# A change to a kernel

A Trainium2 kernel in raw Bass. Each change is traced through the code before it is run; then its result is given, and at the end why.

## The inputs

From the reference program:

~~~python
D_MODEL = 1024
BATCH = 1
SEQ = 512
DEPTH = 2
DEC_BATCH = 8
DEC_SEQ = 1
PAST_LEN = 4096
PAGE_SIZE = 128
ML_HEADS = 4
ML_DH = 128
ML_W = ML_HEADS * ML_DH
GLA_HEADS = 4
GLA_DK = 64
GLA_DV = 128
GLA_KW = GLA_HEADS * GLA_DK
GLA_VW = GLA_HEADS * GLA_DV
GLA_RANK = 16
GLA_TAU = 16.0
POOL_GROUPS = 4
POOL_GDIM = 128
POOL_W = POOL_GROUPS * POOL_GDIM
POOL_WINDOWS = (2, 4, 8, 16)
POOL_BUF = 15
N_BRANCH = 3
CHUNK = 64
D_FF = 2816
N_EXPERTS = 8
TOP_K = 2
D_FF_EXPERT = 1408
N_DENSE = (DEPTH + 1) // 2
N_MOE = DEPTH // 2
EPS = 1e-6
NEG = -1e30
IN_SPLITS = (ML_W, ML_W, ML_W, ML_HEADS, ML_HEADS, ML_W,
             GLA_KW, GLA_KW, GLA_VW, GLA_RANK, GLA_VW,
             POOL_W, N_BRANCH * D_MODEL)
D_IN = sum(IN_SPLITS)
kernel_name = 'hybrid_mlstm_gla_pool_decoder_step'
~~~

The reference program's inputs, by name, type and shape:

~~~text
x_prompt: float32 [1, 512, 1024]
x_sample: float32 [8, 1, 1024]
state_mlstm_C: float32 [2, 8, 4, 128, 128]
state_mlstm_n: float32 [2, 8, 4, 128]
state_mlstm_m: float32 [2, 8, 4]
state_gla_S: float32 [2, 8, 4, 64, 128]
state_pool_buf: float32 [2, 8, 15, 512]
norm1_g: float32 [2, 1024]
w_in: float32 [2, 1024, 7192]
mlstm_if_bias: float32 [2, 2, 4]
mlstm_norm_g: float32 [2, 512]
gla_gate_w: float32 [2, 16, 256]
gla_gate_b: float32 [2, 256]
gla_norm_g: float32 [2, 512]
pool_w: float32 [2, 4, 128, 128]
pool_scale: float32 [2, 512]
w_branch: float32 [2, 3, 512, 1024]
w_out: float32 [2, 1024, 1024]
norm2_g: float32 [2, 1024]
ffn_wg: float32 [1, 1024, 2816]
ffn_wu: float32 [1, 1024, 2816]
ffn_wd: float32 [1, 2816, 1024]
router_w: float32 [1, 1024, 8]
moe_wg: float32 [1, 8, 1024, 1408]
moe_wu: float32 [1, 8, 1024, 1408]
moe_wd: float32 [1, 8, 1408, 1024]
final_norm_g: float32 [1024]
~~~

## The kernel

This version passes the check below. Parts that the changes do not touch are left out, as marked.

~~~python
from contextlib import ExitStack
import numpy as np
import concourse.bass as bass
from concourse import mybir
F32 = mybir.dt.float32
F32R = mybir.dt.float32r
ALU = mybir.AluOpType
ACT = mybir.ActivationFunctionType
AX = mybir.AxisListType
P = 128
DEPTH = 2
D = 1024
KT = D // P
NP_TOK, NS_TOK = 512, 8
T = NP_TOK + NS_TOK
HALF = T // 2
TT = NP_TOK // P
H = 4
# ... lines 19 to 22 left out
E = 8
# ... lines 24 to 33 left out
Z_SMALL, Z_GK, Z_GQ, Z_GV, Z_Q, Z_K, Z_V, Z_PU, Z_MO = 0, 1, 3, 5, 9, 13, 17, 21, 25
# ... lines 35 to 42 left out
S_JOB = 3 * FE_TILES
# ... lines 44 to 49 left out
O_MIX = O_OUT + KT
O_DOWN = 2 * F_TILES
O_FFN = O_DOWN + KT
O_LAYER1 = O_MIX + O_FFN
# ... lines 54 to 62 left out
C_ID, C_ONE, C_NEG, C_KEEP, C_SEL, C_INV, C_IOTA = 0, 128, 256, 384, 512, 1024, 1088
# ... lines 64 to 67 left out
class Steps:
    def __init__(self, sem, **phases):
        self.sem, self.end, n = sem, {}, 0
        for name, k in phases.items():
            n += k
            self.end[name] = n
        self.total = n
    def after(self, name, rep=0):
        return rep * self.total + self.end[name]
# ... lines 77 to 80 left out
    before = sum(place(m) == place(n) for m in range(n + 1))
    a_turn = range(MOE0, MOE0 + S_JOB) if n >= MOE0 else range(FF_TURN)
    return 16 * before + j * (16 * sum(place(m) == place(n) for m in a_turn))
def turn(n):
# ... lines 85 to 95 left out
def decoder(nc, slabs, x_in, vectors, if_bias, gate_w, pool_w, consts, ml_m0, ml_n0, ml_C0,
            gla_S0, pool_in, pool_old, y_out, C_p, C_s, n_p, n_s, m_p, m_s, S_p, S_s, pool_u,
            pool_keep, gates_kept):
    ctx = ExitStack()
    def sb(name, shape, dt=F32, where=ctx):
        return where.enter_context(nc.sbuf_tensor(name, shape, dt))
    def sem(name):
# ... lines 103 to 108 stand in the diff
    raw = sb("raw", [P, RAW, KT, P])
    w_hi = sb("w_hi", [P, SPL, KT, P], F32R)
    w_lo = sb("w_lo", [P, SPL, KT, P], F32R)
    con = sb("con", [P, N_CONST])
    vec = sb("vec", [P, DEPTH, N_VEC])
    ifb = sb("ifb", [H, DEPTH, 2])
    sq = sb("sq", [P, 2, T])
    rs = sb("rs", [P, 2, T])
    ident = con[:, C_ID:C_ID + P]
    ones = con[:, C_ONE:C_ONE + P]
    neg_mask = con[:, C_NEG:C_NEG + P]
    keep_mask = con[:, C_KEEP:C_KEEP + P]
    select = con[0:H, C_SEL:C_SEL + H * P].rearrange("k (r c) -> k r c", c=P)
# ... lines 122 to 128 left out
    br = sb("br", [P, 12, T], where=mix)
    gla_in = ExitStack()
    gq = sb("gq", [P, 2, T], where=gla_in)
    gk = sb("gk", [P, 2, T], where=gla_in)
    gv = sb("gv", [P, H, T], where=gla_in)
# ... lines 134 to 148 left out
    w3 = sb("w3", [H, 3, NS_TOK], where=early)
    w3b = sb("w3b", [P, H, 3 * NS_TOK], where=early)
    w3t = sb("w3t", [NS_TOK, 3, H], where=early)
# ... lines 152 to 154 left out
    ea = sb("ea", [P, 2, NS_TOK], where=early)
    gla_mem, gla_a, gla_b, gla_c = ExitStack(), ExitStack(), ExitStack(), ExitStack()
    qz = sb("qz", [P, H, T], where=gla_mem)
# ... lines 158 to 161 left out
    S = sb("S", [P, 2, P], where=gla_a)
# ... lines 163 to 165 left out
    gla_i.close()
    dec = sb("dec", [P, 2, T], where=gla_b)
    gla_b.close()
# ... lines 169 to 180 stand in the diff
    kt = sb("kt", [P, TT, P], where=ml_mem)
    vt = sb("vt", [P, TT, P], where=ml_mem)
    wgt = sb("wgt", [P, TT, NP_TOK], where=ml_mem)
    dm = sb("dm", [P, TT, P], where=ml_mem)
    den = sb("den", [P, NP_TOK], where=ml_mem)
    den2 = sb("den2", [P, NP_TOK], where=ml_mem)
    vw = sb("vw", [P, TT, P], where=ml_mem)
    wcol = sb("wcol", [P, TT], where=ml_mem)
    C_t = sb("C_t", [P, H, P], where=ml_mem)
    n_row = sb("n_row", [1, H * P], where=ml_mem)
# ... lines 191 to 206 stand in the diff
    br_lo = sb("br_lo", [P, 12, T], F32R, where=late)
    mixed = sb("mixed", [P, KT, T], where=late)
    gs = sb("gs", [P, GATE_PLACES, T], where=late)
# ... lines 210 to 276 left out
    small_scaled, gate_scaled = sem("small_scaled"), sem("gate_scaled")
    gain_diag_ready, gain_row_ps, gain_row_ready = sem("gain_diag"), sem("gain_row_ps"), sem("gain_row")
    small_copied = sem("small_copied")
# ... lines 280 to 300 stand in the diff
        pool_phases[f"mm{gi}"] = 1
        pool_phases[f"y{gi}"] = 1
    po = Steps(sem("pool"), **pool_phases)
# ... lines 304 to 310 left out
    rt = Steps(sem("routing"), logits=1, turn=1, lt=2, cmp=2, tie=1, rank=1, sum=1, picks=3, mask=1,
               counted=1, pass1=1, pass2=1, pass3=1, ends=1, first=1, base=1, slot=1, prod=1, sumslot=1,
               index=1, past=1, expert=1, tables=3)
    wt = Steps(sem("shares"), norm=1, mx=1, sub=1, exp=1, tot=1, rtot=1, prob=1, mine=1, p2=1, two=1, rtwo=1,
# ... lines 315 to 333 left out
    def evac(o, j=0):
        return emptied[o % 2], j * FF_TILES + (o // 2 + 1)
# ... lines 336 to 342 left out
        at = N_GATES * l + k
# ... lines 344 to 381 left out
        return ((po.sem, po.after("y3", l)), (st_S, 16 * (l + 1)), (st_Ss, 32 * (l + 1)),
                (st_C, 16 * H * (l + 1)), (st_nm, 48 * (l + 1)), (st_Cs, 16 * H * (l + 1)),
                (st_ns, 16 * (l + 1)))
    @block.sync
    def _(sp):
        sp.dma_start(vec[:], vectors).then_inc(vectors_in, 16)
        def load(n):
# ... lines 389 to 392 left out
            if 0 <= i < N_GATES:
                sp.wait_ge(*evac(l * O_LAYER1 + Z_MO + i))
                sp.dma_start(gates_kept[l, i], sq[:, i % 2]).then_inc(gate_stored[i % 2], 16)
        turns_from = S_MIX + 2 * FF_REST
        for i in range(2):
            half = slice(i * KT // 2, (i + 1) * KT // 2)
            sp.dma_start(x[:, half], x_in[:, half]).then_inc(x_in_half[i], 16)
# ... lines 400 to 413 left out
        with sp.Fori(0, passes_sp) as j:
            own = sp.value_load(jt[:, bass.ds(j, 1)], min_val=0, max_val=(E - 1) * S_JOB)
            after = sp.value_load(jt[:, bass.ds(j + 1, 1)], min_val=0, max_val=(E - 1) * S_JOB)
            for i in range(RAW, S_JOB + RAW):
# ... lines 418 to 420 left out
                sp.dma_start(raw[:, place(n)],
                             slabs[bass.ds(first, 1)].rearrange("o p k c -> p (o k) c")).then_inc(
# ... lines 423 to 430 left out
    def _(pool):
        steps = [0]
        def step(ins):
            ins.then_inc(po.sem, 1)
            steps[0] += 1
            pool.wait_ge(po.sem, steps[0])
        def pool_average(l, gi):
            w, tt_op = WINDOWS[gi], nc.gpsimd.tensor_tensor
            src, shift = br[:, 8 + gi, 0:NP_TOK], 1
            for level in range(gi + 1):
                to = pa[:, level % 2]
# ... lines 442 to 444 left out
            if gi > 0:
                pool.wait_ge(po.sem, po.after(f"mm{gi - 1}", l))
# ... lines 447 to 449 left out
            half = w // 2
# ... lines 451 to 457 left out
            pool.wait_ge(po.sem, po.after(f"y{gi}", l))
        for l in range(DEPTH):
            if l > 0:
                pool.wait_ge(*evac(O_LAYER1 - 1))
                pool.wait_ge(*evac(O_LAYER1 - 2))
            else:
# ... lines 464 to 482 stand in the diff
            pool.wait_ge(pool_loaded, 32 * (l + 1))
            steps[0] = po.total * l
            step(nc.gpsimd.tensor_copy(ext[:, :, :, POOL_BUF], br[:, 8:12, NP_TOK:T]))
# ... lines 486 to 490 left out
            pool.dma_start(n_p[l], n_row[:]).then_inc(st_nm, 16)
            pool.dma_start(m_p[l], row_b[:, NP_TOK - 1:NP_TOK]).then_inc(st_nm, 16)
            pool.dma_start(m_s[l], m_new[:]).then_inc(st_nm, 16)
# ... lines 494 to 511 stand in the diff
                pool.wait_ge(s, n)
            for k in range(N_GATES):
                if k >= GATE_PLACES:
# ... lines 515 to 517 left out
                    else:
                        pool.wait_ge(*evac(l * O_LAYER1 + branch_out(before)))
# ... lines 520 to 522 left out
            if l == 0:
                for k in range(N_GATES - 2, N_GATES):
                    pool.wait_ge(*evac(branch_out(k)))
                nc.gpsimd.memset(zeros[:], 0.0).then_inc(zeros_ready, 1)
                pool.wait_ge(zeros_ready, 1)
                pool.dma_start(slots.rearrange("s d -> (s d)").rearrange("(p n c) -> p n c", p=P, c=ZEROS),
                               zeros[:].unsqueeze(1).to_broadcast([P, 25, ZEROS])).then_inc(
                                   slots_zeroed, 16)
                pool.wait_ge(slots_zeroed, 16)
        def load_rows(first):
            pool.dma_start(rows_in[:], slots[bass.ds(first, P)]).then_inc(rows_loaded, 16)
            for b in range(4):
                pool.dma_start(rest_in[REST * b:REST * (b + 1)],
                               slots[bass.ds(first + P, REST), D // 4 * b:D // 4 * (b + 1)]).then_inc(
# ... lines 537 to 550 left out
        def store_y(j):
            pool.wait_ge(y_main, j + 2)
            pool.dma_start(slots[bass.ds(j * CAP, P)], yt[:, 0]).then_inc(y_stored, 16)
            pool.wait_ge(y_added, j + 2)
            pool.dma_start(slots[bass.ds(j * CAP + P, REST)], yt[0:REST, 1]).then_inc(y_stored, 16)
# ... lines 556 to 579 left out
    def _(act):
        def split_hi(n, j=0):
            act.wait_ge(arrived[place(n)], arrivals(n, j))
            if n >= SPL:
                act.wait_ge(slab_done, j * turn(n) + (n - SPL + 1))
            nc.scalar.activation(w_hi[:, n % SPL], raw[:, place(n)], ACT.Copy).then_inc(hi_ready, 1)
# ... lines 586 to 602 left out
        def inputs(l, nb, ob):
            for i in range(Z_Q):
# ... lines 605 to 607 left out
                if i == 0:
# ... lines 609 to 612 left out
                    nc.scalar.activation(row_i[:], row_i[:], ACT.Identity,
                                         bias=ifb[:, l, 0:1]).then_inc(rows.sem, 1)
                    nc.scalar.activation(row_f[:], row_f[:], ACT.Identity,
                                         bias=ifb[:, l, 1:2]).then_inc(rows.sem, 1)
        def gla(l):
# ... lines 618 to 624 left out
            act.wait_ge(rows.sem, rows.after("abs", l))
            nc.scalar.activation(row_M[:], row_M[:], ACT.Exp, scale=-1.0).then_inc(rows.sem, 1)
# ... lines 627 to 629 left out
            act.wait_ge(rows.sem, rows.after("exp", l))
            nc.scalar.activation(row_M[:], row_M[:], ACT.Ln, bias=1.0).then_inc(rows.sem, 1)
# ... lines 632 to 637 left out
            nc.scalar.activation(ea[:], la[:, :, NP_TOK:T], ACT.Exp, scale=1.0 / 16).then_inc(g.sem, 1)
# ... lines 639 to 643 left out
                                 scale=-1.0 / 16).then_inc(g.sem, 1)
            fill(2)
            for tt in range(TT):
# ... lines 647 to 652 stand in the diff
            fill(1)
            for tt in range(TT):
                rep = TT * l + tt
                fill(1)
                act.wait_ge(gc.sem, gc.after("o", rep))
                nc.scalar.activation(br[:, 4:8, token_tile(tt)],
                                     ps[:, 6, :].rearrange("p (h t) -> p h t", t=P),
                                     ACT.Copy).then_inc(gc.sem, 1)
                if tt == 2:
                    act.wait_ge(rows.sem, rows.after("m", l))
                    nc.scalar.activation(row_f[:, 0:NP_TOK], row_b[:, 0:NP_TOK], ACT.Exp,
                                         scale=-1.0).then_inc(rows.sem, 1)
# ... lines 665 to 667 left out
        def mlstm(l):
            act.wait_ge(rows.sem, rows.after("sdiff", l))
            nc.scalar.activation(w3[:], w3[:], ACT.Exp).then_inc(rows.sem, 1)
            fill(4)
            for h in range(H):
                rep = H * l + h
                at = lambda name: act.wait_ge(ml.sem, ml.after(name, rep))
                at("turn")
                nc.scalar.activation(kt[:], ps[:, 4].rearrange("p (a d) -> p a d", d=P),
                                     ACT.Copy).then_inc(ml.sem, 1)
# ... lines 678 to 687 left out
                nc.scalar.activation(C_t[:, h], ps[:, 5, 0:P], ACT.Copy).then_inc(ml.sem, 1)
                nc.scalar.activation(n_row[:, h * P:(h + 1) * P], ps[0:1, 5, P:2 * P],
                                     ACT.Copy).then_inc(ml.sem, 1)
                at("cst")
                nc.scalar.activation(den[:], ps[:, 7], ACT.Abs).then_inc(ml.sem, 1)
                fill(2)
                pool_out(l, h)
# ... lines 695 to 701 stand in the diff
            nc.scalar.activation(halves(br[:, 8 + gi]), ps[:, 4:6, 0:HALF], ACT.Copy,
                                 scale=vec[:, l, V_PS + gi:V_PS + gi + 1]).then_inc(po.sem, 1)
        def head_norm(l):
            act.wait_ge(ds.sem, ds.after("h", H * l + H - 1))
            for t in range(9):
                if t < 8:
# ... lines 708 to 710 left out
                    nc.scalar.activation(q[:, t % 2], br[:, t], ACT.Square).then_inc(hn_sq, 1)
# ... lines 712 to 727 left out
        def fill(k):
            for _ in range(k):
                i, half = divmod(fills[0], 2)
                fills[0] += 1
                if half or i >= N_FILL:
                    continue
                split_hi(fills[1] * LAYER1 + Z_Q + i + 2)
                if i > 0:
                    fill_out(fills[1], i - 1)
        def fill_out(l, i):
# ... lines 738 to 744 left out
            nc.scalar.activation(halves(sq[:, gate % 2]), out_ps(o), ACT.Copy).then_inc(emptied[o % 2], 1)
# ... lines 746 to 748 left out
        def gate_sigmoid(l, k):
            act.wait_ge(gate_scaled, N_GATES * l + k + 1)
            at = gate_back(l, k)[0]
            if H <= k < 2 * H:
                to = mixed[:, k - H]
            else:
                to = gs[:, at]
            nc.scalar.activation(to, gs[:, at], ACT.Sigmoid).then_inc(gate_sig, 1)
        def gates(l):
            for k in range(AHEAD):
                gate_sigmoid(l, k)
            for j in range(2 * H):
# ... lines 761 to 766 left out
                nc.scalar.activation(br_hi[:, j], br[:, j], ACT.Copy).then_inc(br_hi_ready, 1)
                gate_sigmoid(l, j + AHEAD)
        def merge(l, nb, ob):
            def mixed_high(mp):
                act.wait_ge(mix_steps, 16 * l + 4 * (mp + 1))
                for kk in (2 * mp, 2 * mp + 1):
                    nc.scalar.activation(mixed_hi[:, kk], mixed[:, kk], ACT.Copy).then_inc(
# ... lines 774 to 818 left out
        def turned(i, to, of, ready):
# ... lines 820 to 919 left out
    def _(dve):
        tt_op = nc.vector.tensor_tensor
        ts_op = nc.vector.tensor_scalar
        stt_op = nc.vector.scalar_tensor_tensor
        def split_lo(n, j=0):
            dve.wait_ge(hi_ready, j * turn(n) + (n + 1))
# ... lines 926 to 941 left out
        def inputs(l, nb, ob):
            for i in range(Z_Q):
# ... lines 944 to 947 left out
                if i == Z_SMALL:
# ... lines 949 to 954 left out
                    dve.wait_ge(*evac(o))
                    for n_rows, buf in ((H, row_i), (H, row_f), (16, glr)):
                        tt_op(buf[:], buf[:], rs[0:n_rows, 0], ALU.mult).then_inc(small_scaled, 1)
                for first, last, buf, at, scale in ((Z_GK, Z_GQ, gk, 0, None), (Z_GQ, Z_GV, gq, 0, DK ** -0.5),
                                                    (Z_GV, Z_Q, gv, 0, None)):
                    if first <= i < last:
                        to = halves(buf[:, at + i - first])
# ... lines 962 to 966 left out
        def gla(l):
# ... lines 968 to 992 left out
            for h in range(H):
                inc(stt_op(qz[:, h, 0:NP_TOK], gq[:, h // 2, 0:NP_TOK], head_half[:, h % 2:h % 2 + 1],
                           dec[:, h // 2, 0:NP_TOK], ALU.mult, ALU.mult))
                inc(ts_op(qz[:, h, NP_TOK:T], gq[:, h // 2, NP_TOK:T], head_half[:, h % 2:h % 2 + 1],
                          None, ALU.mult))
            inc(tt_op(gk[:, :, 0:NP_TOK], gk[:, :, 0:NP_TOK], la[:, :, 0:NP_TOK], ALU.mult))
            inc(tt_op(ge[:, 2], ge[:, 0], ge[:, 1], ALU.mult))
            inc(nc.vector.memset(S[:], 0.0))
            fill(4)
            at("copyk")
            for tt in range(TT):
                rep = TT * l + tt
                at = lambda name: dve.wait_ge(gc.sem, gc.after(name, rep))
                inc = lambda ins: ins.then_inc(gc.sem, 1)
                at("att")
                inc(tt_op(att[:], ps[:, 4].rearrange("p (h t) -> p h t", t=P),
                          keep_mask.unsqueeze(1).to_broadcast([P, H, P]), ALU.mult))
                for j in range(2):
                    inc(ts_op(S_in[:, j], S[:, j], ge[:, 0, j, tt:tt + 1], None, ALU.mult))
# ... lines 1012 to 1020 left out
                for j in range(2):
                    inc(stt_op(S[:, j], S[:, j], ge[:, 2, j, tt:tt + 1], Ut[:, j], ALU.mult, ALU.add))
                (rows_sums, rows_maxima, rows_negated, rows_samples)[tt](l)
                fill(1)
        def gla_decode(l):
            for j in range(2):
# ... lines 1027 to 1053 stand in the diff
            ins.then_inc(rows.sem, 1)
        pr, sa = slice(0, NP_TOK), slice(NP_TOK, T)
        def rows_gates(l):
            at, inc = rows_at(l), rows_inc
            at("gates")
            inc(stt_op(row_M[:], row_f[:], -1.0, row_f[:], ALU.mult, ALU.max))
# ... lines 1060 to 1080 left out
        def rows_samples(l):
# ... lines 1082 to 1089 left out
            inc(tt_op(w3[:, 1], m_inter[:], m_new[:], ALU.subtract))
            inc(ts_op(w3[:, 2], m_new[:], -1.0, None, ALU.mult))
        def mlstm_columns(l):
            at, inc = rows_at(l), rows_inc
            fill(4)
            at("turn")
# ... lines 1096 to 1101 stand in the diff
                rep = H * l + h
                at = lambda name: dve.wait_ge(ml.sem, ml.after(name, rep))
                inc = lambda ins: ins.then_inc(ml.sem, 1)
                at("turn")
# ... lines 1106 to 1122 left out
                dve.wait_ge(ml.sem, ml.after("p23", rep))
# ... lines 1124 to 1126 left out
                inc(tt_op(den[:], den[:], ps[:, 4], ALU.max))
                at("maxd")
                inc(nc.vector.reciprocal(den2[:], den[:]))
                at("rec")
# ... lines 1131 to 1187 stand in the diff
                fills[0] += 1
                if half or i >= N_FILL:
                    continue
                split_lo(fills[1] * LAYER1 + Z_Q + i + 2)
                if 1 <= i < 1 + N_QKVU:
                    qkvu_out(fills[1], i - 1)
        def qkvu_out(l, i):
            o = l * O_LAYER1 + Z_Q + i
            out_done(l * LAYER1 + Z_Q + i)
            to, root = halves(qkvu(i)), halves(rs[:, 0])
# ... lines 1198 to 1208 left out
        def gates(l):
# ... lines 1210 to 1214 left out
            for t in range(2 * H, 3 * H):
                nc.vector.tensor_copy(br_hi[:, t], br[:, t]).then_inc(br_hi_ready, 1)
# ... lines 1217 to 1219 left out
            for k in range(2 * H):
                dve.wait_ge(hn_rs, 4 * l + k // 2 + 1)
                gain = vec[:, l, V_ML + k:V_ML + k + 1]
                stt_op(br[:, k], br[:, k], gain, mixed[:, k], ALU.mult, ALU.mult).then_inc(hn_n, 1)
                at = gate_back(l, k)[0]
                dve.wait_ge(hn_n, 3 * H * l + k + max(0, k - H) + 1)
                if k >= H:
                    tt_op(br[:, k], br[:, k], gs[:, at], ALU.mult).then_inc(hn_n, 1)
                    dve.wait_ge(hn_n, 3 * H * l + 2 * k - H + 2)
                dve.wait_ge(gate_sig, N_GATES * l + k + 1)
                tt_op(br[:, k], br[:, k], mixed[:, k - H] if k >= H else gs[:, at], ALU.mult).then_inc(gated, 1)
# ... lines 1231 to 1243 left out
        def branch_lo(l, t):
            dve.wait_ge(br_hi_ready, 12 * l + (t + H) % (3 * H) + 1)
            tt_op(br_lo[:, t], br[:, t], br_hi[:, t].bitcast(F32), ALU.subtract).then_inc(br_lo_ready, 1)
        def branch_outs(l, mp, s):
            n, ob = l * LAYER1 + S_BRANCH + 3 * mp + s, l * O_LAYER1
            for i in range(2):
# ... lines 1250 to 1260 left out
                to = gt[:] if s else mixed[:, 2 * mp + i]
                tt_op(halves(to), out_ps(o), halves(gs[:, at]), ALU.mult).then_inc(
                    emptied[o % 2], 1)
                if s > 0:
                    dve.wait_ge(*evac(o))
                    dve.wait_ge(*evac(ob + branch_out(2 * H + 6 * mp + i)))
# ... lines 1267 to 1346 left out
        def routing():
# ... lines 1348 to 1360 left out
            own = lt[:].unsqueeze(3).to_broadcast([P, 5, E, E])
# ... lines 1362 to 1568 left out
    def _(pe):
        mm = nc.tensor.matmul
        def exact(out, a, b, start=True, stop=True):
            return mm(out, a, b, start=start, stop=stop, skip_group_check=True)
# ... lines 1573 to 1580 left out
        def out_free(o, j=0):
            if o >= 2:
                pe.wait_ge(*evac(o - 2, j))
# ... lines 1584 to 1604 left out
        def gla(l, ob):
# ... lines 1606 to 1613 left out
            pe.wait_ge(*evac(ob + Z_Q - 1))
            pe.wait_ge(*evac(ob + Z_Q - 2))
            pe.wait_ge(g.sem, g.after("qk", l))
            for tt in range(TT):
                for h in range(H):
                    ins = nc.tensor.transpose(ps[:, 4 + tt, h * P:(h + 1) * P], gv[:, h, token_tile(tt)],
                                              ident)
# ... lines 1621 to 1626 stand in the diff
                                              ident)
                ins.then_inc(g.sem, 1)
            fill(1)
            pe.wait_ge(g.sem, g.after("copyk", l))
            for tt in range(TT):
                rep = TT * l + tt
                if tt > 0:
                    pe.wait_ge(gc.sem, gc.after("ns", rep - 1))
# ... lines 1635 to 1640 left out
                ins.then_inc(gc.sem, 1)
                fill(1)
                pe.wait_ge(gc.sem, gc.after("sin", rep))
                for h in range(H):
                    out = ps[:, 6, h * P:(h + 1) * P]
                    exact(out, gvt[:, tt, h * P:(h + 1) * P], att[:, h], True, False)
                    ins = exact(out, S_in[:, h // 2], qz[:, h, token_tile(tt)], False, True)
# ... lines 1648 to 1675 stand in the diff
            pe.wait_ge(rows.sem, rows.after("sexp", l))
            pe.wait_ge(dg.sem, dg.after("oc", 2 * l + 1))
            for tt in range(TT):
                nc.tensor.transpose(ps[:, 4, H * tt:H * tt + H], row_i[:, token_tile(tt)],
                                    ident[0:H, 0:H])
            for a in range(3):
# ... lines 1682 to 1693 stand in the diff
                if h > 0:
                    pe.wait_ge(po.sem, po.after(f"y{h - 1}", l))
                for tt in range(TT):
                    nc.tensor.transpose(ps[:, 4, tt * P:(tt + 1) * P], k[:, h, token_tile(tt)], ident)
                    nc.tensor.transpose(ps[:, 5, tt * P:(tt + 1) * P], v[:, h, token_tile(tt)], ident)
                exact(ps[:, 6], select[:, h], row_M[:, 0:NP_TOK]).then_inc(ml.sem, 1)
# ... lines 1700 to 1725 left out
                pe.wait_ge(ml.sem, ml.after("h", rep))
                pe.wait_ge(po.sem, po.after(f"w{h}", l))
                for hf in range(2):
                    ins = exact(ps[:, 4 + hf, 0:HALF], pw[:, h], pd[:, HALF * hf:HALF * (hf + 1)])
# ... lines 1730 to 1756 stand in the diff
                i = 8 * l + t
                pe.wait_ge(hn_sq, i + 1)
                if t >= 2:
                    pe.wait_ge(hn_ln, i - 1)
                for hf in range(2):
                    ins = exact(ps[:, 4 + 2 * (t % 2) + hf, 0:HALF], ones,
# ... lines 1763 to 1766 left out
        def fill(k):
            for _ in range(k):
                i, half = divmod(fills[0], 2)
                fills[0] += 1
                if i >= N_FILL:
                    continue
                n, o = fills[1] * LAYER1 + Z_Q + i, fills[1] * O_LAYER1 + Z_Q + i
                if not half:
                    slab_ready(n)
                    out_free(o)
                for kk in range(4 * half, 4 * half + 4):
                    ins = tile_product(out_ps(o), n % SPL, kk, h_hi, h_lo, kk, kk == 0, kk == KT - 1)
                if half:
                    ins.then_inc(slab_done, 1)
# ... lines 1781 to 1831 left out
        def turn_tile(i, of, turned):
# ... lines 1833 to 1836 left out
            ins.then_inc(turned, 1)
# ... lines 1838 to 1952 left out
def _slabs(a):
    out = []
    widths = (512, 512, 512, 4, 4, 512, 256, 256, 512, 16, 512, 512, 3072)
    mq, mk, mv, mi, mf, mo, gq, gk, gv, glr, go, pu, gates = np.cumsum((0,) + widths[:-1]).tolist()
    for l in range(DEPTH):
# ... lines 1958 to 1968 left out
        for m in range(0, D, 2 * P):
            half = {(n, c): _columns(wb[n], (c,))[0] for n in range(3) for c in (m, m + P)}
# ... lines 1971 to 2045 left out
        args.append(nc.dram_tensor(name, arrays[name].shape, F32, kind="ExternalInput").ap())
    for name, shape in outs.items():
        args.append(nc.dram_tensor(name, shape, F32, kind="ExternalOutput").ap())
# ... lines 2049 to 2062 left out
~~~

## The check

Each version is built for the chip and then run in the instruction-level simulator with its race detector on. The run must end, and the outputs must be finite and agree with the reference within bounds. A version can fail by a data race, a semaphore race, a deadlock, NaN or inf, wrong values, a read of memory that it has not written, or a refusal by the build. The simulator fills memory that was never written with NaN and refuses most reads of bytes that still belong to an earlier tile.

## Change 1, to the kernel above

~~~diff
--- before.py
+++ after.py
@@ -103,6 +103,9 @@
         return ctx.enter_context(nc.semaphore(name))
     ps = ctx.enter_context(nc.psum_tensor("ps", [P, 8, 512], F32))
     slots = nc.dram_tensor("token_slots", (SLOTS, D), F32).ap()
+    v_rows = nc.dram_tensor("gla_value_rows", (DEPTH, H, NS_TOK, P), F32).ap()
+    kq_rows = nc.dram_tensor("mlstm_key_query_rows", (DEPTH, 2, H, NS_TOK, P), F32).ap()
+    den_rows = nc.dram_tensor("mlstm_reciprocals", (DEPTH, 1, NS_TOK * H), F32).ap()
     x = sb("x", [P, KT, T])
     h_hi = sb("h_hi", [P, KT, T], F32R)
     h_lo = sb("h_lo", [P, KT, T], F32R)
@@ -169,12 +172,12 @@
     att = sb("att", [P, H, P], where=gla_c)
     S_in = sb("S_in", [P, 2, P], where=gla_c)
     Ut = sb("Ut", [P, 2, P], where=gla_c)
+    gv8 = sb("gv8", [NS_TOK, H, P], where=gla_c)
     gla_c.close()
     gla_a.close()
     gd = ExitStack()
-    Ss = sb("Ss", [P, NS_TOK, P], where=gd)
-    gdiag = sb("gdiag", [NS_TOK, 2, NS_TOK, P], where=gd)
-    gt8 = sb("gt8", [NS_TOK, 3, P], where=gd)
+    Ss = sb("Ss", [P, 2, NS_TOK, P], where=gd)
+    vb = sb("vb", [P, 2, NS_TOK, P], where=gd)
     gd.close()
     gla_mem.close()
     ml_mem = ExitStack()
@@ -191,16 +194,15 @@
     ml_mem.close()
     samp = ExitStack()
     Cs = sb("Cs", [P, 2, NS_TOK, P], where=samp)
-    Cq = sb("Cq", [P, NS_TOK, P], where=samp)
-    diag = sb("diag", [NS_TOK, 2, NS_TOK, P], where=samp)
-    tok8 = sb("tok8", [NS_TOK, 3, P], where=samp)
+    kb = sb("kb", [P, 2, NS_TOK, P], where=samp)
+    qb = sb("qb", [P, 2, NS_TOK, P], where=samp)
+    sb("end_of_n_row", [P, NS_TOK], where=samp)
     n_s0 = sb("n_s0", [NS_TOK, H, P], where=samp)
-    nq = sb("nq", [NS_TOK, P], where=samp)
-    n_tmp = sb("n_tmp", [NS_TOK, P], where=samp)
-    dcol = sb("dcol", [NS_TOK, 3], where=samp)
-    rdiag = sb("rdiag", [NS_TOK, NS_TOK], where=samp)
+    kq8 = sb("kq8", [NS_TOK, 2, H, P], where=samp)
+    den8 = sb("den8", [NS_TOK, 3, H], where=samp)
+    rec_b = sb("rec_b", [P, NS_TOK, H], where=samp)
     num8 = sb("num8", [P, NS_TOK], where=samp)
-    vs8 = sb("vs8", [P, NS_TOK], where=samp)
+    vs8 = sb("vs8", [P, H, NS_TOK], where=samp)
     samp.close()
     early.close()
     br_hi = sb("br_hi", [P, 12, T], F32R, where=late)
@@ -280,21 +282,22 @@
     act_scaled, gate_done = sem("act_scaled"), sem("gate_done")
     h_hi_ready, h_lo_ready = sem("h_hi_ready"), sem("h_lo_ready")
     ggw_in, m0_in, n0_in = sem("ggw_in"), sem("m0_in"), sem("n0_in")
-    S_in_s, C_in, pool_loaded = sem("S_in_s"), [sem("C_in0"), sem("C_in1")], sem("pool_loaded")
+    S_in_s, C_in, pool_loaded = [sem("S_in_s0"), sem("S_in_s1")], [sem("C_in0"), sem("C_in1")], sem("pool_loaded")
     st_S, st_C, st_nm, st_Cs, st_ns, st_Ss, st_pu, st_y, st_keep = (
         sem(n) for n in ("st_S", "st_C", "st_nm", "st_Cs", "st_ns", "st_Ss", "st_pu", "st_y", "st_keep"))
     g = Steps(sem("gla"), loga_pe=1, y=2, abs=2, exp=1, ln=1, loga=1, scan=8, diff=8, clip=1, e=5,
-              qk=11, turn=TT, copy=TT, turnk=TT, copyk=TT)
+              qk=11, turn=TT, copy=TT, turnk=TT, copyk=TT + 1)
     gc = Steps(sem("gla_chunk"), att=1, mask=1, sin=2, o=1, ocopy=1, su=4, ns=2)
-    dg = Steps(sem("gla_decode"), turn=1, copy=1, diag=2, decay=1, add=1, o=1, oc=1)
+    dg = Steps(sem("gla_decode"), scaled=2, add=1, o=1, oc=1)
     rows = Steps(sem("rows"), gates=2, abs=2, exp=1, ln=1, logf=1, b=1, a=1, M=1, m=2, enm=1,
-                 inter=1, smax=1, sdiff=3, sexp=1, turn=1, turned=3)
+                 inter=1, smax=1, sdiff=3, sexp=1, turn=1, turned=4)
     ml = Steps(sem("mlstm"), turn=1, copies=2, dm=1, exps=7, scol=1, sc01=1, p01=2, sc23=1, p23=2,
                vw=1, out=1, cst=2, absd=1, maxd=1, rec=1, h=1)
-    ds = Steps(sem("mlstm_decode"), vs=1, turn=1, copy=1, diag=2, carry=1, nt=1, n=1, nq=1, den=1,
-               dabs=1, dmax=1, drec=1, rd=1, add=1, cq=1, num=1, h=1)
-    outer_done, gla_outer_done = sem("outer_done"), sem("gla_outer_done")
-    reciprocals_spread = sem("reciprocals_spread")
+    sn = Steps(sem("sample_norm"), vs=1, nt=1, n=1, nsum=1, nq=1, den=1, dabs=1, dmax=1, drec=1)
+    ds = Steps(sem("mlstm_decode"), scaled=2, add=1, cq=1, num=1, h=1)
+    v_rows_stored, vb_in = sem("v_rows_stored"), [sem("vb_in0"), sem("vb_in1")]
+    kq_rows_stored, den_stored, rec_in = sem("kq_rows_stored"), sem("den_stored"), sem("rec_in")
+    kb_in, qb_in = [sem("kb_in0"), sem("kb_in1")], [sem("qb_in0"), sem("qb_in1")]
     pool_phases = {"ext": 1}
     for gi in range(4):
         pool_phases[f"w{gi}"] = 3 * (gi + 1) + 5
@@ -464,19 +467,26 @@
                 pool.dma_start(pool_keep, pool_old).then_inc(st_keep, 16)
             pool.dma_start(m_s0[:], ml_m0[l]).then_inc(m0_in, 16)
             pool.dma_start(ggw[:], gate_w[l]).then_inc(ggw_in, 16)
+            pool.wait_ge(g.sem, g.after("copyk", l))
+            pool.dma_start(v_rows[l].rearrange("h b e -> b h e"), gv8[:]).then_inc(v_rows_stored, 16)
+            pool.wait_ge(v_rows_stored, 16 * (l + 1))
             pool.wait_ge(gc.sem, gc.after("ns", TT * l + TT - 1))
+            for j in range(2):
+                pool.dma_start(Ss[:, j], gla_S0[l, j]).then_inc(S_in_s[j], 16)
+                for half in range(2):
+                    own = v_rows[l, 2 * j + half].rearrange("b e -> (b e)").unsqueeze(0)
+                    pool.dma_start(vb[64 * half:64 * half + 64, j].rearrange("p b e -> p (b e)"),
+                                   own.to_broadcast([64, NS_TOK * P])).then_inc(vb_in[j], 16)
             pool.dma_start(S_p[l], S[:]).then_inc(st_S, 16)
             for j in range(2):
-                i = 2 * l + j
-                if j == 0:
-                    pool.wait_ge(st_S, 16 * (l + 1))
-                else:
-                    pool.wait_ge(st_Ss, 16 * i)
-                pool.dma_start(Ss[:], gla_S0[l, j]).then_inc(S_in_s, 16)
-                pool.wait_ge(dg.sem, dg.after("oc", i))
-                pool.dma_start(S_s[l, j], Ss[:]).then_inc(st_Ss, 16)
+                pool.wait_ge(dg.sem, dg.after("oc", 2 * l + j))
+                pool.dma_start(S_s[l, j], Ss[:, j]).then_inc(st_Ss, 16)
+            pool.wait_ge(st_S, 16 * (l + 1))
+            pool.dma_start(n_s0[:], ml_n0[l]).then_inc(n0_in, 16)
             pool.dma_start(pw[:], pool_w[l]).then_inc(pool_loaded, 16)
             pool.dma_start(ext[:, :, :, 0:POOL_BUF], pool_in[l]).then_inc(pool_loaded, 16)
+            pool.wait_ge(rows.sem, rows.after("turned", l))
+            pool.dma_start(kq_rows[l].rearrange("a h b e -> b a h e"), kq8[:]).then_inc(kq_rows_stored, 16)
             for i in range(2):
                 pool.wait_ge(*evac(l * O_LAYER1 + Z_MO - 1 - i))
             pool.dma_start(pool_u[l], br[:, 8:12, NP_TOK - POOL_BUF:T]).then_inc(st_pu, 16)
@@ -494,18 +504,30 @@
             pool.wait_ge(ml.sem, ml.after("h", H * l + H - 1))
             pool.wait_ge(st_C, 16 * H * (l + 1))
             pool.wait_ge(st_nm, 48 * (l + 1))
-            pool.dma_start(n_s0[:], ml_n0[l]).then_inc(n0_in, 16)
+            pool.wait_ge(kq_rows_stored, 16 * (l + 1))
+            def across(to, a, h, landed):
+                own = kq_rows[l, a, h].rearrange("b e -> (b e)").unsqueeze(0)
+                pool.dma_start(to[:, h % 2].rearrange("p b e -> p (b e)"),
+                               own.to_broadcast([P, NS_TOK * P])).then_inc(landed[h % 2], 16)
+            for h in range(2):
+                pool.dma_start(Cs[:, h], ml_C0[l, h]).then_inc(C_in[h], 16)
+                across(kb, 0, h, kb_in)
+                across(qb, 1, h, qb_in)
+            pool.wait_ge(sn.sem, sn.after("drec", l))
+            pool.dma_start(den_rows[l, 0].rearrange("(b h) -> b h", h=H), den8[:, 2]).then_inc(den_stored, 16)
+            pool.wait_ge(den_stored, 16 * (l + 1))
+            pool.dma_start(rec_b[:].rearrange("p b h -> p (b h)"),
+                           den_rows[l].to_broadcast([P, NS_TOK * H])).then_inc(rec_in, 16)
+            pool.dma_start(n_s[l], n_s0[:]).then_inc(st_ns, 16)
             for h in range(H):
                 i = H * l + h
-                if h == 0:
-                    pool.dma_start(Cs[:, 0], ml_C0[l, 0]).then_inc(C_in[0], 16)
-                if h > 0:
-                    pool.wait_ge(st_Cs, 16 * i)
-                if h + 1 < H:
-                    pool.dma_start(Cs[:, (h + 1) % 2], ml_C0[l, h + 1]).then_inc(C_in[(h + 1) % 2], 16)
                 pool.wait_ge(ds.sem, ds.after("h", i))
                 pool.dma_start(C_s[l, h], Cs[:, h % 2]).then_inc(st_Cs, 16)
-            pool.dma_start(n_s[l], n_s0[:]).then_inc(st_ns, 16)
+                if h + 2 < H:
+                    across(kb, 0, h + 2, kb_in)
+                    across(qb, 1, h + 2, qb_in)
+                    pool.wait_ge(st_Cs, 16 * (i + 1))
+                    pool.dma_start(Cs[:, h % 2], ml_C0[l, h + 2]).then_inc(C_in[h % 2], 16)
             pool.wait_ge(st_Cs, 16 * H * (l + 1))
             pool.wait_ge(st_ns, 16 * (l + 1))
             for s, n in mixers_done(l):
@@ -647,6 +669,8 @@
                 act.wait_ge(g.sem, g.after("turn", l))
                 nc.scalar.activation(gvt[:, tt], ps[:, 4 + tt], ACT.Copy).then_inc(g.sem, 1)
             fill(1)
+            act.wait_ge(g.sem, g.after("turnk", l))
+            nc.scalar.activation(gv8[:], ps[0:NS_TOK, 4:8, 256:256 + P], ACT.Copy).then_inc(g.sem, 1)
             for tt in range(TT):
                 act.wait_ge(g.sem, g.after("turnk", l))
                 nc.scalar.activation(gkt[:, tt], ps[:, 4 + tt, 0:256], ACT.Copy).then_inc(g.sem, 1)
@@ -695,7 +719,7 @@
                 fill(1)
             fill(2)
             for h in range(H):
-                fill(5)
+                fill(4)
         def pool_out(l, gi):
             act.wait_ge(po.sem, po.after(f"mm{gi}", l))
             act.wait_ge(st_pu, 16 * (l + 1))
@@ -1027,27 +1051,20 @@
                 rep = 2 * l + j
                 at = lambda name: dve.wait_ge(dg.sem, dg.after(name, rep))
                 inc = lambda ins: ins.then_inc(dg.sem, 1)
-                at("turn")
-                inc(nc.vector.tensor_copy(gt8[:], ps[0:NS_TOK, 4, 0:3 * P].rearrange(
-                    "b (a d) -> b a d", d=P)))
-                at("copy")
-                for half in range(2):
-                    spread(inc, gdiag[:, half], gt8[:, 1 + half])
-                fill(2)
-                dve.wait_ge(S_in_s, 16 * (rep + 1))
-                inc(tt_op(Ss[:], Ss[:], ea[:, j].unsqueeze(2).to_broadcast([P, NS_TOK, P]), ALU.mult))
-                at("decay")
-                dve.wait_ge(gla_outer_done, rep + 1)
-                inc(tt_op(Ss[:].rearrange("p (a b) d -> p a (b d)", a=2), Ss[:].rearrange("p (a b) d -> p a (b d)", a=2),
-                          ps[:, 4:6], ALU.add))
-                fill(2)
+                if j > 0:
+                    dve.wait_ge(dg.sem, dg.after("oc", rep - 1))
+                dve.wait_ge(S_in_s[j], 16 * (l + 1))
+                inc(by_token(Ss[:, j], ea[:, j]))
+                dve.wait_ge(vb_in[j], 32 * (l + 1))
+                inc(by_token(vb[:, j], gk[:, j, NP_TOK:T]))
+                at("scaled")
+                inc(tt_op(Ss[:, j], Ss[:, j], vb[:, j], ALU.add))
+                fill(4)
                 at("o")
                 inc(nc.vector.tensor_copy(br[:, 4 + 2 * j:6 + 2 * j, NP_TOK:T],
                                           ps[:, 6, 0:16].rearrange("p (b h) -> p h b", h=2)))
-        def spread(inc, to, rows8):
-            inc(tt_op(to, rows8.unsqueeze(1).to_broadcast([NS_TOK, NS_TOK, P]),
-                      ident[0:NS_TOK, 0:NS_TOK].unsqueeze(2).to_broadcast([NS_TOK, NS_TOK, P]),
-                      ALU.mult))
+        def by_token(state, factors):
+            return tt_op(state, state, factors.unsqueeze(2).to_broadcast([P, NS_TOK, P]), ALU.mult)
         def rows_at(l):
             return lambda name, more=0: dve.wait_ge(rows.sem, rows.after(name, l) + more)
         def rows_inc(ins):
@@ -1096,6 +1113,7 @@
             inc(nc.vector.tensor_copy(acol[:], ps[:, 4, 0:16].rearrange("p (a h) -> p a h", h=H)))
             inc(nc.vector.tensor_copy(w3t[:], ps[0:NS_TOK, 4, 32:44].rearrange("p (a h) -> p a h", h=H)))
             inc(nc.vector.tensor_copy(w3b[:], ps[:, 5, 0:96].rearrange("p (h w) -> p h w", h=H)))
+            inc(nc.vector.tensor_copy(kq8[:].rearrange("b a h e -> b a (h e)"), ps[0:NS_TOK, 6:8]))
             at("turned")
         def mlstm(l):
             for h in range(H):
@@ -1131,57 +1149,58 @@
                 inc(tt_op(br[:, h, 0:NP_TOK], ps[:, 6], den2[:], ALU.mult))
                 fill(3)
                 at("h")
+        def sample_norms(l):
+            at = lambda name: dve.wait_ge(sn.sem, sn.after(name, l))
+            inc = lambda ins: ins.then_inc(sn.sem, 1)
+            keys, queries = kq8[:, 0], kq8[:, 1]
+            over_heads = lambda w: w.unsqueeze(2).to_broadcast([NS_TOK, H, P])
+            inc(tt_op(vs8[:], v[:, :, NP_TOK:T], w3b[:, :, 0:NS_TOK], ALU.mult))
+            dve.wait_ge(kq_rows_stored, 16 * (l + 1))
+            inc(tt_op(keys, keys, over_heads(w3t[:, 0]), ALU.mult))
+            dve.wait_ge(n0_in, 16 * (l + 1))
+            at("nt")
+            inc(tt_op(n_s0[:], n_s0[:], over_heads(w3t[:, 1]), ALU.mult))
+            at("n")
+            inc(tt_op(n_s0[:], n_s0[:], keys, ALU.add))
+            at("nsum")
+            inc(tt_op(queries, queries, n_s0[:], ALU.mult))
+            at("nq")
+            inc(nc.vector.tensor_reduce(den8[:, 0], queries, AX.X, ALU.add))
+            at("den")
+            inc(stt_op(den8[:, 1], den8[:, 0], -1.0, den8[:, 0], ALU.mult, ALU.max))
+            at("dabs")
+            inc(tt_op(den8[:, 1], den8[:, 1], w3t[:, 2], ALU.max))
+            at("dmax")
+            inc(nc.vector.reciprocal(den8[:, 2], den8[:, 1]))
         def mlstm_decode(l):
             fill(2)
             dve.wait_ge(st_C, 16 * H * (l + 1))
             dve.wait_ge(st_nm, 48 * (l + 1))
-            for i in range(2):
-                dve.wait_ge(*evac(l * O_LAYER1 + Z_PU - 1 - i))
+            sample_norms(l)
             for h in range(H):
-                rep, C_h = H * l + h, Cs[:, h % 2]
+                rep, b = H * l + h, h % 2
+                C_h = Cs[:, b]
                 at = lambda name: dve.wait_ge(ds.sem, ds.after(name, rep))
                 inc = lambda ins: ins.then_inc(ds.sem, 1)
                 if h > 0:
                     dve.wait_ge(ds.sem, ds.after("h", rep - 1))
-                inc(tt_op(vs8[:], v[:, h, NP_TOK:T], w3b[:, h, 0:NS_TOK], ALU.mult))
-                at("turn")
-                inc(nc.vector.tensor_copy(tok8[:], ps[0:NS_TOK, 4, 0:3 * P].rearrange(
-                    "b (a d) -> b a d", d=P)))
-                at("copy")
-                for a in range(2):
-                    spread(inc, diag[:, a], tok8[:, 1 + a])
+                dve.wait_ge(C_in[b], 16 * (rep // 2 + 1))
+                inc(by_token(C_h, w3b[:, h, NS_TOK:2 * NS_TOK]))
+                dve.wait_ge(kb_in[b], 16 * (rep // 2 + 1))
+                inc(by_token(kb[:, b], vs8[:, h]))
                 fill(2)
-                dve.wait_ge(C_in[h % 2], 16 * (rep // 2 + 1))
-                inc(tt_op(C_h, C_h, w3b[:, h, NS_TOK:2 * NS_TOK].unsqueeze(2).to_broadcast(
-                    [P, NS_TOK, P]), ALU.mult))
-                inc(ts_op(n_tmp[:], tok8[:, 1], w3t[:, 0, h:h + 1], None, ALU.mult))
-                at("nt")
-                dve.wait_ge(n0_in, 16 * (l + 1))
-                inc(stt_op(n_s0[:, h], n_s0[:, h], w3t[:, 1, h:h + 1], n_tmp[:], ALU.mult, ALU.add))
-                at("n")
-                inc(tt_op(nq[:], n_s0[:, h], tok8[:, 2], ALU.mult))
-                at("nq")
-                inc(nc.vector.tensor_reduce(dcol[:, 0:1], nq[:], AX.X, ALU.add))
-                at("den")
-                inc(stt_op(dcol[:, 1:2], dcol[:, 0:1], -1.0, dcol[:, 0:1], ALU.mult, ALU.max))
-                at("dabs")
-                inc(ts_op(dcol[:, 1:2], dcol[:, 1:2], w3t[:, 2, h:h + 1], None, ALU.max))
-                at("dmax")
-                inc(nc.vector.reciprocal(dcol[:, 2:3], dcol[:, 1:2]))
-                at("drec")
-                inc(ts_op(rdiag[:], ident[0:NS_TOK, 0:NS_TOK], dcol[:, 2:3], None, ALU.mult))
-                dve.wait_ge(outer_done, rep + 1)
-                C2 = C_h.rearrange("p (a b) d -> p a (b d)", a=2)
-                inc(tt_op(C2, C2, ps[:, 4:6], ALU.add))
+                at("scaled")
+                inc(tt_op(C_h, C_h, kb[:, b], ALU.add))
                 at("add")
-                inc(tt_op(Cq[:].rearrange("p (a b) d -> p a (b d)", a=2), C2, ps[:, 6:8], ALU.mult))
+                dve.wait_ge(qb_in[b], 16 * (rep // 2 + 1))
+                inc(tt_op(qb[:, b], qb[:, b], C_h, ALU.mult))
                 fill(2)
                 at("cq")
-                inc(nc.vector.tensor_reduce(num8[:], Cq[:], AX.X, ALU.add))
+                inc(nc.vector.tensor_reduce(num8[:], qb[:, b], AX.X, ALU.add))
                 at("num")
-                dve.wait_ge(reciprocals_spread, rep + 1)
-                inc(tt_op(br[:, h, NP_TOK:T], num8[:], ps[:, 4, 0:NS_TOK], ALU.mult))
-                fill(1)
+                if h == 0:
+                    dve.wait_ge(rec_in, 16 * (l + 1))
+                inc(tt_op(br[:, h, NP_TOK:T], num8[:], rec_b[:, :, h], ALU.mult))
         def fill(k):
             for _ in range(k):
                 i, half = divmod(fills[0], 2)
@@ -1621,6 +1640,8 @@
                 ins.then_inc(g.sem, 1)
             fill(1)
             pe.wait_ge(g.sem, g.after("copy", l))
+            for h in range(H):
+                nc.tensor.transpose(ps[0:NS_TOK, 4 + h, 256:256 + P], gv[:, h, NP_TOK:T], ident)
             for tt in range(TT):
                 for j in range(2):
                     ins = nc.tensor.transpose(ps[:, 4 + tt, j * P:(j + 1) * P], gk[:, j, token_tile(tt)],
@@ -1648,28 +1669,14 @@
                 ins.then_inc(gc.sem, 1)
                 fill(1)
         def gla_decode(l):
-            pe.wait_ge(gc.sem, gc.after("ns", TT * l + TT - 1))
             for j in range(2):
                 rep = 2 * l + j
+                fill(4)
                 if j > 0:
                     pe.wait_ge(dg.sem, dg.after("oc", rep - 1))
-                sa = slice(NP_TOK, T)
-                nc.tensor.transpose(ps[0:NS_TOK, 4, 0:P], gk[:, j, sa], ident)
-                nc.tensor.transpose(ps[0:NS_TOK, 4, P:2 * P], gv[:, 2 * j, sa], ident)
-                nc.tensor.transpose(ps[0:NS_TOK, 4, 2 * P:3 * P], gv[:, 2 * j + 1, sa],
-                                    ident).then_inc(dg.sem, 1)
-                fill(2)
-                pe.wait_ge(dg.sem, dg.after("diag", rep))
-                for half in range(2):
-                    for c in range(2):
-                        ins = exact(ps[64 * half:64 * half + 64, 4 + c],
-                                    gt8[:, 0, 64 * half:64 * half + 64],
-                                    gdiag[:, half, 4 * c:4 * c + 4])
-                ins.then_inc(gla_outer_done, 1)
-                fill(2)
                 pe.wait_ge(dg.sem, dg.after("add", rep))
                 for b in range(NS_TOK):
-                    ins = exact(ps[:, 6, 2 * b:2 * b + 2], Ss[:, b], qz[:, 2 * j:2 * j + 2, NP_TOK + b])
+                    ins = exact(ps[:, 6, 2 * b:2 * b + 2], Ss[:, j, b], qz[:, 2 * j:2 * j + 2, NP_TOK + b])
                 ins.then_inc(dg.sem, 1)
         def mlstm(l):
             fill(4)
@@ -1682,12 +1689,16 @@
                 nc.tensor.transpose(ps[0:NS_TOK, 4, 32 + H * a:32 + H * a + H], w3[:, a],
                                     ident[0:H, 0:H])
             for h in range(H):
-                ins = exact(ps[:, 5, 24 * h:24 * h + 24], select[:, h], w3[:].rearrange("h a b -> h (a b)"))
+                exact(ps[:, 5, 24 * h:24 * h + 24], select[:, h], w3[:].rearrange("h a b -> h (a b)"))
+            for i in range(2):
+                pe.wait_ge(*evac(l * O_LAYER1 + Z_PU - 1 - i))
+            for a, rows_of in enumerate((k, q)):
+                for h in range(H):
+                    ins = nc.tensor.transpose(ps[0:NS_TOK, 6 + a, h * P:(h + 1) * P],
+                                              rows_of[:, h, NP_TOK:T], ident)
             ins.then_inc(rows.sem, 1)
             pe.wait_ge(rows.sem, rows.after("turned", l))
             pe.wait_ge(st_Ss, 32 * (l + 1))
-            for i in range(2):
-                pe.wait_ge(*evac(l * O_LAYER1 + Z_PU - 1 - i))
             for h in range(H):
                 rep = H * l + h
                 at = lambda name: pe.wait_ge(ml.sem, ml.after(name, rep))
@@ -1730,27 +1741,7 @@
                 ins.then_inc(po.sem, 1)
                 fill(1)
         def mlstm_decode(l):
-            fill(2)
-            pe.wait_ge(po.sem, po.after("y3", l))
-            for h in range(H):
-                rep = H * l + h
-                at = lambda name: pe.wait_ge(ds.sem, ds.after(name, rep))
-                at("vs")
-                nc.tensor.transpose(ps[0:NS_TOK, 4, 0:P], vs8[:], ident)
-                nc.tensor.transpose(ps[0:NS_TOK, 4, P:2 * P], k[:, h, NP_TOK:T], ident)
-                nc.tensor.transpose(ps[0:NS_TOK, 4, 2 * P:3 * P], q[:, h, NP_TOK:T],
-                                    ident).then_inc(ds.sem, 1)
-                fill(2)
-                at("diag")
-                for c in range(2):
-                    exact(ps[:, 4 + c], tok8[:, 0], diag[:, 0, 4 * c:4 * c + 4])
-                for c in range(2):
-                    ins = exact(ps[:, 6 + c], ones[0:NS_TOK], diag[:, 1, 4 * c:4 * c + 4])
-                ins.then_inc(outer_done, 1)
-                fill(2)
-                at("add")
-                exact(ps[:, 4, 0:NS_TOK], ones[0:NS_TOK], rdiag[:]).then_inc(reciprocals_spread, 1)
-                fill(1)
+            fill(2 + 4 * H)
         def head_norm(l):
             pe.wait_ge(po.sem, po.after("y3", l))
             for t in range(8):
~~~

### Trace

1. Hunks in order.
- Three DRAM scratch tensors are added: `v_rows`, `kq_rows`, `den_rows`.
- `gv8` joins `gla_c`. `gd` becomes `Ss` and `vb`, 8192 B each. `samp` is rebuilt with `kb`, `qb`, a 32 B pad, `n_s0`, `kq8`, `den8`, `rec_b` and a wider `vs8`.
- `copyk` becomes 5, `dg` 5 steps, `turned` 4, `sn` 9, `ds` 6. Load semaphores are split by parity.
- Pool stores rows, broadcasts them back, and issues the `Ss` loads before `S_p`. It loads `n_s0` early and prefetches the first two heads.
- ACT copies `gv8`, and its decode `fill` goes 5 to 4.
- DVE decodes by broadcast multiplies, with norms for all heads at once.
- PE adds transposes into banks 4-7 and loses its outer products.

2. `gv8`: PE writes `ps[0:NS_TOK, 4 + h, 256:256 + P]` after `g.after("copy")`, so ACT has finished reading all four banks. The `gk` transposes follow on the same queue in columns 0-255, and the last of them completes `turnk`. ACT reads `4:8, 256:384` after `turnk`, giving [8,4,128]. ACT posts 1+4 increments and `copyk` is TT+1 = 5. The chunk loop waits for `copyk` before it reuses bank 4. PE and ACT agree.

3. Values: `v_rows[l]` is stored as h b e, with `v_rows_stored` 16, then 32. For j=0 partitions 0-63 receive head 0 and 64-127 head 1; for j=1 heads 2 and 3. `vb_in[j]` gains 32 per layer and DVE waits `32 * (l + 1)`. The removed product had stationary `gt8[:, 0, 64*half...]` (keys) and spread values, which is key on partitions times value along the row. `vb * gk[:, j, NP_TOK:T]` is the same product, and `Ss * ea + vb` keeps the old update.

4. `dg`: DVE posts 2 for scaled and 1 for add, PE posts `o`, DVE posts `oc`: 5. PE lost its wait for gc `ns`; can it overwrite bank 6 while ACT still copies the last chunk? PE waits `add`, DVE needed `S_in_s[j]`, and Pool issued that load after the complete gc count for tt=3. That count includes `ocopy`, so the chain orders the access.

5. Fills: PE now runs `fill(4)` before waiting for `add`. DVE performs `scaled` and `add` without needing PE, then fills 4. PE can therefore stall in a fill only until DVE reaches its own. For j=1 PE again fills first, while DVE, once released by `o`, posts `oc`, adds and fills. There is no cycle. Both engines still total 8 here.

6. Does `Ss` loading now overwrite `S` before `S_p` reads it? The old code waited `st_S` before the load; the new one issues `Ss`, `vb`, then `S_p`. `gla_a` is closed before `gd` opens, so the position of `S` matters, and lines 158 to 161 and 163 to 165 are left out. One bound is visible: the old DVE wrote `gt8` and `gdiag`, gd bytes 4096 to 13824, with no `st_S` wait, so `S` is not there. It is either in the first 4096 bytes or past 13824. If `gvt` (8192), `gkt` (4096) and `la` (4160) precede it in `gla_a`, it starts at least 16448 in, past the new 16384. The printed code does not prove this.

7. `n_s0` gives a hint. From the shared base `ml_mem` ends at 4096+8192+2048*4+16+4096 = 24592. In `samp`, 3*8192+32 = 24608 is where `n_s0` begins, past `n_row` even with 32 B rounding. With the layout of step 6, gd spans 8320 to 24704 and `S` sits near 24.8 KB, under `n_s0`. Pool waits `st_S` directly before `pool.dma_start(n_s0[:]...)`, which fits. It waits `oc` of j=1 but not `st_Ss`; there the overlap is only the tail of `vb`, already read by the add. These waits fit `S` lying past `vb`, though the suspicion of step 6 remains open.

8. `kq8` starts at 26656, clear of `ml_mem`. PE waits for both parities of v's evacuation (`Z_PU - 1 - i`), which lies after q and k. It also waited `oc` 2l+1, which frees bank 6; bank 7's last earlier use precedes `ns`. DVE copies `ps[0:8, 6:8]` as [8,2,512] into an equal view. Four copies meet `turned=4`. The evac wait now precedes `turned`; DVE shows no fill between `turned` and the first ml `turn`, which needed the same evacuations before, so DVE had already issued them.

9. `sample_norms`: nine increments meet nine steps, and each dependent read has its `at`. Keys are overwritten only after `kq_rows_stored`. `n*w1 + k*w0`, the sum with q, abs, max with `w3t[:, 2]` and the reciprocal repeat the old formulas. Does dropping DVE's evac wait expose `v`? DVE passed ml `turn`, which PE posted after that evac, so no.

10. Sample loop: the old stationary was `vs`, so the state has value on partitions and key along the row; `kb * vs8[:, h]` agrees. `kb_in[b]` waits at rep 0,1,2,3,4 are 16, 16, 32, 32, 48, against two loads per parity per layer. Reloads of `kb` and `qb` follow `ds` `h`, after both were read. The `Cs` reload waits `st_Cs >= 16*(i+1)` with exactly i+1 stores issued, so no partial count can satisfy it. The load of h=3 follows head 1 likewise. `ds` has 6 increments for 6 steps.

11. Reciprocals: `den8[:, 2]` goes out as (b h), is awaited, and is spread to [P,32]; `rec_b[:, :, h]` matches. Pool waits for `drec` only after issuing everything `sample_norms` needs (`n_s0`, `kq_rows`). No wait loop forms. The DMA load of `Cs`, `kb`, `qb` over `ml_mem` follows ml `h`, `st_C` and `st_nm`.

12. Fills in decode: PE `2 + 4H` = 18, ACT 2+4*4 = 18, DVE 2+4*(2+2) = 18. DVE's removed `fill(1)` accounts for 5 to 4. `N_FILL` is left out; DVE's visible calls alone give 4+4+8+4+12+18 = 50. Head norm on PE waits `y3`, which orders banks 4 and 5, and ml `h` orders 6 and 7. ACT squares into `q` after `ds` `h`, and the PE transposes of `q` were long before.

13. Operands: no DMA or Pool instruction names PSUM, and writes to PSUM stay with PE. Space: `gla_c` grows 2048 B and `samp` about 6 KB, and the peak cannot be formed from the printed lines.

14. No certain fault was found. The riskiest access is the `Ss`/`vb` load ahead of the store of `S`. Only the bytes of `S` past `vb` would close it, which the `st_S` wait before `n_s0` suggests. A race there ranks first among failures, and space or too few fills after it. The forecast is a pass.

Verdict before the run: it passes the check (chance of passing: 77 in 100).

### Result

The version passed the check. It also gave the right result on a Trainium2 chip.

## Why change 1 passed

A near version failed with a data race:

~~~text
PsumBankConflict: PSUM bank conflict (core 0): Activation READ(ps) and the earlier DVE READ(ps) both use PSUM bank 4, partitions 0-31, and nothing orders them: the earlier instruction is DVE instruction #82 and engine Activation is only synchronized with DVE instructions through #81.
Prior Instruction I-3942 : DVE TensorCopy wait:S[gla]>=53 out=[dt.float32@gv8_set:[[512, 8], [1, 512]]] in=[dt.float32@ps_set+2304:[[4096, 8], [512, 4], [1, 128]]]  update:S[gla]++1
Current Instruction I-1945 : ACT Activation wait:S[gla]>=53 out=[dt.float32@gkt_set:[[1024, 128], [1, 256]]] in=[dt.float32@ps_set+2048:[[4096, 128], [1, 256]], 0, 1, 0] func=ActivationFunctionType.Copy  update:S[gla]++1
~~~

From that version to this one:

~~~diff
--- before.py
+++ after.py
@@ -482,4 +482,5 @@
                 pool.wait_ge(dg.sem, dg.after("oc", 2 * l + j))
                 pool.dma_start(S_s[l, j], Ss[:, j]).then_inc(st_Ss, 16)
+            pool.wait_ge(st_S, 16 * (l + 1))
             pool.dma_start(n_s0[:], ml_n0[l]).then_inc(n0_in, 16)
             pool.dma_start(pw[:], pool_w[l]).then_inc(pool_loaded, 16)
@@ -669,4 +670,6 @@
                 nc.scalar.activation(gvt[:, tt], ps[:, 4 + tt], ACT.Copy).then_inc(g.sem, 1)
             fill(1)
+            act.wait_ge(g.sem, g.after("turnk", l))
+            nc.scalar.activation(gv8[:], ps[0:NS_TOK, 4:8, 256:256 + P], ACT.Copy).then_inc(g.sem, 1)
             for tt in range(TT):
                 act.wait_ge(g.sem, g.after("turnk", l))
@@ -1020,8 +1023,5 @@
             inc(tt_op(ge[:, 2], ge[:, 0], ge[:, 1], ALU.mult))
             inc(nc.vector.memset(S[:], 0.0))
-            fill(2)
-            at("turnk")
-            inc(nc.vector.tensor_copy(gv8[:], ps[0:NS_TOK, 4:8, 256:256 + P]))
-            fill(2)
+            fill(4)
             at("copyk")
             for tt in range(TT):
~~~

The riskiest new access is the sample-value copy out of PSUM. PE puts `gv` rows in columns 256-383 of banks 4-7, beside the `gk` transposes, so `ps[0:NS_TOK, 4:8, 256:256 + P]` shares its banks with the four `gkt` copies. All become legal at the same count: `turnk` ends at 53 on `gla`, and `copyk` at 58.

The passing version issues the copy with `nc.scalar.activation(gv8[:], ...)`, on the engine that makes the `gkt` copies. Only one engine then reads these banks between `turnk` and `copyk`, and the last of the five increments lets the chunk loop reuse bank 4.

The near version made this copy with `nc.vector.tensor_copy`. The message names the pair: DVE I-3942 and ACT I-1945 both wait `S[gla]>=53`, both read bank 4 in the quadrant of partitions 0-31 (DVE reads 8 of them), and Activation is synchronized with DVE only through #81, before #82. Disjoint columns do not help. The PSUM page of the Trainium skill gives the deciding rule: two engines on one bank and quadrant at once collide, reads against reads included. The message enforces it. By that page the near version would raise `PSUM_COLLISION` where the reads overlap; on a chip the near version was not run. The diff also adds Pool's `st_S` wait before the load of `n_s0`; the message says nothing about that wait, and it orders neither of the two reads.

The trace in hindsight. The forecast was right. Step 2 decided the key place: ACT makes both the `gv8` and `gkt` copies after `turnk`, and 1+4 increments meet `copyk`. It checked PE against ACT but never asked whether a second engine reads those banks, so the read-against-read rule went unstated. Steps 6 and 7 rested on a guessed layout of left-out buffers, and step 8's remark on bank 7 on left-out lines of the chunk loop. The checker found no race from loading `Ss` and `vb` before `S_p`, and the build found space; both doubts close for this version. The byte addresses guessed for `S` remain unconfirmed.

To carry over. When a copy out of PSUM is added beside existing copies released by the same semaphore count, check which engine issues each one: two engines reading one bank and quadrant need an order between them, even for disjoint columns.
